# Placement of the narrow experts' weight units between the wide units in the mixed MoE schedule

A Trainium2 kernel in raw Bass, reviewed for correctness before it was run.

## The reference

~~~python
import jax, jax.numpy as jnp
from jax import lax
import numpy as np
D_MODEL = 1024
BATCH = 1
SEQ = 256
DEPTH = 2
DEC_BATCH = 8
DEC_SEQ = 4
PAST_LEN = 2048
PAGE_SIZE = 128
N_META = 16
CONV_WIDTH = 31
D_CONV = D_MODEL
N_HEADS = D_MODEL // 64
QK_NOPE = 64
QK_ROPE = 32
V_HEAD = 64
KV_LORA = 4 * QK_NOPE
Q_LORA = D_MODEL // 2
ROPE_BASE = 10000.0
Q_BLOCK = 128
D_FF = 2816
N_EXPERTS = 8
TOP_K = 2
D_EXPERT = 7 * D_MODEL // 2
N_CONV_LAYERS = (DEPTH + 1) // 2
N_ATTN_LAYERS = DEPTH // 2
N_DENSE_LAYERS = (DEPTH + 1) // 2
N_MOE_LAYERS = DEPTH // 2
ALPHA = (2.0 * DEPTH) ** 0.25
BETA = (8.0 * DEPTH) ** -0.25
SM_SCALE = (QK_NOPE + QK_ROPE) ** -0.5
LN_EPS = 1e-5
RMS_EPS = 1e-6
kernel_name = 'conformer_mla_hybrid_decode_step'
def layer_norm(x, g, b):
    xf = x.astype(jnp.float32)
    mu = jnp.mean(xf, -1, keepdims=True)
    var = jnp.mean(jnp.square(xf - mu), -1, keepdims=True)
    return ((xf - mu) * lax.rsqrt(var + LN_EPS) * g + b).astype(x.dtype)
def rms_norm(x, g):
    xf = x.astype(jnp.float32)
    return (xf * lax.rsqrt(jnp.mean(jnp.square(xf), -1, keepdims=True) + RMS_EPS) * g).astype(x.dtype)
def rope(x, pos):
    half = QK_ROPE // 2
    freqs = ROPE_BASE ** (-jnp.arange(half, dtype=jnp.float32) / half)
    ang = pos[:, None] * freqs[None, :]
    ang = ang.reshape(ang.shape[:1] + (1,) * (x.ndim - 3) + (half,))
    cos, sin = jnp.cos(ang), jnp.sin(ang)
    xf = x.astype(jnp.float32)
    x1, x2 = xf[..., :half], xf[..., half:]
    return jnp.concatenate([x1 * cos - x2 * sin, x2 * cos + x1 * sin], -1).astype(x.dtype)
def swiglu(x, w_gu, w_down, width):
    h = x @ w_gu
    return (jax.nn.silu(h[..., :width]) * h[..., width:]) @ w_down
def moe_swiglu(x, w_router, w_gu, w_down):
    logits = jnp.einsum('btd,de->bte', x, w_router).astype(jnp.float32)
    top_val, top_idx = lax.top_k(logits, TOP_K)
    top_w = jax.nn.softmax(top_val, axis=-1)
    gate = jnp.sum(jax.nn.one_hot(top_idx, N_EXPERTS, dtype=jnp.float32) * top_w[..., None], axis=-2).astype(x.dtype)
    out = jnp.zeros_like(x)
    for e in range(N_EXPERTS):
        out = out + gate[..., e:e + 1] * swiglu(x, w_gu[e], w_down[e], D_EXPERT)
    return out
def conv_mixer(x, past, w_in, b_in, w_dw, b_dw, g_ln, b_ln, w_out):
    h = x @ w_in + b_in
    u = h[..., :D_CONV] * jax.nn.sigmoid(h[..., D_CONV:])
    if past is None:
        buf = jnp.pad(u, ((0, 0), (CONV_WIDTH - 1, 0), (0, 0)))
    else:
        buf = jnp.concatenate([past.astype(u.dtype), u], axis=1)
    conv = lax.conv_general_dilated(buf, w_dw[:, None, :].astype(u.dtype), window_strides=(1,), padding='VALID',
                                    dimension_numbers=('NWC', 'WIO', 'NWC'), feature_group_count=D_CONV) + b_dw
    y = jax.nn.silu(layer_norm(conv, g_ln, b_ln)) @ w_out
    return y, buf[:, -(CONV_WIDTH - 1):, :]
def mla_project(x, pos, w_in, g_q, g_kv, w_uq, w_uk):
    h = x @ w_in
    c_q = rms_norm(h[..., :Q_LORA], g_q)
    c_kv = rms_norm(h[..., Q_LORA:Q_LORA + KV_LORA], g_kv)
    k_rope = rope(h[..., Q_LORA + KV_LORA:], pos)
    q = jnp.einsum('btc,chd->bthd', c_q, w_uq)
    q_rope = rope(q[..., QK_NOPE:], pos)
    q_lat = jnp.einsum('bthd,rhd->bthr', q[..., :QK_NOPE], w_uk)
    return q_lat, q_rope, c_kv, k_rope
def mla_output(o_lat, w_uv, w_out):
    v = jnp.einsum('bthr,rhv->bthv', o_lat, w_uv)
    return jnp.einsum('bthv,hvd->btd', v, w_out)
def prompt_latent_attention(q_lat, q_rope, c_kv, k_rope):
    b, t = q_lat.shape[0], q_lat.shape[1]
    pad = (-t) % Q_BLOCK
    n_blk = (t + pad) // Q_BLOCK
    qb = jnp.pad(q_lat, ((0, 0), (0, pad), (0, 0), (0, 0))).reshape(b, n_blk, Q_BLOCK, N_HEADS, KV_LORA).transpose(1, 0, 2, 3, 4)
    rb = jnp.pad(q_rope, ((0, 0), (0, pad), (0, 0), (0, 0))).reshape(b, n_blk, Q_BLOCK, N_HEADS, QK_ROPE).transpose(1, 0, 2, 3, 4)
    q_pos = jnp.arange(n_blk * Q_BLOCK).reshape(n_blk, Q_BLOCK)
    k_pos = jnp.arange(t)
    def block(args):
        q_b, r_b, p_b = args
        s = (jnp.einsum('bqhr,bkr->bhqk', q_b, c_kv) + jnp.einsum('bqhd,bkd->bhqk', r_b, k_rope)).astype(jnp.float32) * SM_SCALE
        s = jnp.where(k_pos[None, :] <= p_b[:, None], s, -jnp.inf)
        p = jax.nn.softmax(s, axis=-1).astype(c_kv.dtype)
        return jnp.einsum('bhqk,bkr->bqhr', p, c_kv)
    o = lax.map(block, (qb, rb, q_pos))
    return o.transpose(1, 0, 2, 3, 4).reshape(b, n_blk * Q_BLOCK, N_HEADS, KV_LORA)[:, :t]
def sample_latent_attention(q_lat, q_rope, ckv_past, kr_past, ckv_new, kr_new):
    n_new = ckv_new.shape[1]
    s_past = (jnp.einsum('bqhr,bkr->bhqk', q_lat, ckv_past) + jnp.einsum('bqhd,bkd->bhqk', q_rope, kr_past)).astype(jnp.float32) * SM_SCALE
    s_new = (jnp.einsum('bqhr,bkr->bhqk', q_lat, ckv_new) + jnp.einsum('bqhd,bkd->bhqk', q_rope, kr_new)).astype(jnp.float32) * SM_SCALE
    causal = jnp.arange(n_new)[None, :] <= jnp.arange(n_new)[:, None]
    s_new = jnp.where(causal, s_new, -jnp.inf)
    m = jnp.maximum(s_past.max(-1, keepdims=True), s_new.max(-1, keepdims=True))
    p_past = jnp.exp(s_past - m)
    p_new = jnp.exp(s_new - m)
    inv = 1.0 / (p_past.sum(-1, keepdims=True) + p_new.sum(-1, keepdims=True))
    dt = ckv_new.dtype
    return (jnp.einsum('bhqk,bkr->bqhr', (p_past * inv).astype(dt), ckv_past)
            + jnp.einsum('bhqk,bkr->bqhr', (p_new * inv).astype(dt), ckv_new))
def setup_inputs(seed: int = 0) -> dict:
    key = jax.random.key(seed)
    ks = iter(jax.random.split(key, 32))
    def nrm(shape, scale):
        return jax.random.normal(next(ks), shape, jnp.float32) * scale
    n_pages = PAST_LEN // PAGE_SIZE
    n_used = DEC_BATCH * n_pages
    n_pool = n_used + n_used // 4
    d = D_MODEL
    inputs = {}
    inputs['x_prompt'] = nrm((BATCH, SEQ, d), 1.0)
    inputs['x_sample'] = nrm((DEC_BATCH, DEC_SEQ, d), 1.0)
    inputs['state_conv'] = nrm((N_CONV_LAYERS, DEC_BATCH, CONV_WIDTH - 1, D_CONV), 0.5)
    inputs['cache_ckv'] = nrm((N_ATTN_LAYERS, n_pool, PAGE_SIZE, KV_LORA), 1.0)
    inputs['cache_krope'] = nrm((N_ATTN_LAYERS, n_pool, PAGE_SIZE, QK_ROPE), 1.0)
    inputs['page_table'] = jax.random.permutation(next(ks), n_pool)[:n_used].reshape(DEC_BATCH, n_pages).astype(jnp.int32)
    inputs['meta_tokens'] = nrm((N_META, d), 1.0)
    inputs['conv_w_in'] = nrm((N_CONV_LAYERS, d, 2 * D_CONV), d ** -0.5)
    inputs['conv_b_in'] = nrm((N_CONV_LAYERS, 2 * D_CONV), 0.02)
    inputs['conv_w_dw'] = nrm((N_CONV_LAYERS, CONV_WIDTH, D_CONV), CONV_WIDTH ** -0.5)
    inputs['conv_b_dw'] = nrm((N_CONV_LAYERS, D_CONV), 0.02)
    inputs['conv_ln_g'] = 1.0 + nrm((N_CONV_LAYERS, D_CONV), 0.02)
    inputs['conv_ln_b'] = nrm((N_CONV_LAYERS, D_CONV), 0.02)
    inputs['conv_w_out'] = nrm((N_CONV_LAYERS, D_CONV, d), D_CONV ** -0.5 * BETA)
    inputs['mla_w_in'] = nrm((N_ATTN_LAYERS, d, Q_LORA + KV_LORA + QK_ROPE), d ** -0.5)
    inputs['mla_g_q'] = 1.0 + nrm((N_ATTN_LAYERS, Q_LORA), 0.02)
    inputs['mla_g_kv'] = 1.0 + nrm((N_ATTN_LAYERS, KV_LORA), 0.02)
    inputs['mla_w_uq'] = nrm((N_ATTN_LAYERS, Q_LORA, N_HEADS, QK_NOPE + QK_ROPE), Q_LORA ** -0.5)
    inputs['mla_w_uk'] = nrm((N_ATTN_LAYERS, KV_LORA, N_HEADS, QK_NOPE), KV_LORA ** -0.5)
    inputs['mla_w_uv'] = nrm((N_ATTN_LAYERS, KV_LORA, N_HEADS, V_HEAD), KV_LORA ** -0.5)
    inputs['mla_w_out'] = nrm((N_ATTN_LAYERS, N_HEADS, V_HEAD, d), (N_HEADS * V_HEAD) ** -0.5 * BETA)
    inputs['ffn_w_gu'] = nrm((N_DENSE_LAYERS, d, 2 * D_FF), d ** -0.5)
    inputs['ffn_w_down'] = nrm((N_DENSE_LAYERS, D_FF, d), D_FF ** -0.5 * BETA)
    inputs['moe_w_router'] = nrm((N_MOE_LAYERS, d, N_EXPERTS), d ** -0.5)
    inputs['moe_w_gu'] = nrm((N_MOE_LAYERS, N_EXPERTS, d, 2 * D_EXPERT), d ** -0.5)
    inputs['moe_w_down'] = nrm((N_MOE_LAYERS, N_EXPERTS, D_EXPERT, d), D_EXPERT ** -0.5 * BETA)
    inputs['ln_g'] = 1.0 + nrm((DEPTH, 2, d), 0.02)
    inputs['ln_b'] = nrm((DEPTH, 2, d), 0.02)
    return inputs
def reference(x_prompt, x_sample, state_conv, cache_ckv, cache_krope, page_table, meta_tokens,
              conv_w_in, conv_b_in, conv_w_dw, conv_b_dw, conv_ln_g, conv_ln_b, conv_w_out,
              mla_w_in, mla_g_q, mla_g_kv, mla_w_uq, mla_w_uk, mla_w_uv, mla_w_out,
              ffn_w_gu, ffn_w_down, moe_w_router, moe_w_gu, moe_w_down, ln_g, ln_b):
    meta = jnp.broadcast_to(meta_tokens[None].astype(x_prompt.dtype), (x_prompt.shape[0], N_META, D_MODEL))
    xp = jnp.concatenate([meta, x_prompt], axis=1)
    xs = x_sample
    n_dec = xs.shape[0]
    pos_p = jnp.arange(xp.shape[1], dtype=jnp.float32)
    pos_s = PAST_LEN + jnp.arange(xs.shape[1], dtype=jnp.float32)
    conv_p, conv_s, ckv_p, kr_p, ckv_s, kr_s = [], [], [], [], [], []
    for i in range(DEPTH):
        j = i // 2
        if i % 2 == 0:
            cw = (conv_w_in[j], conv_b_in[j], conv_w_dw[j], conv_b_dw[j], conv_ln_g[j], conv_ln_b[j], conv_w_out[j])
            mp, st_p = conv_mixer(xp, None, *cw)
            ms, st_s = conv_mixer(xs, state_conv[j], *cw)
            conv_p.append(st_p)
            conv_s.append(st_s)
        else:
            pw = (mla_w_in[j], mla_g_q[j], mla_g_kv[j], mla_w_uq[j], mla_w_uk[j])
            q_lat, q_rope, c_kv, k_rope = mla_project(xp, pos_p, *pw)
            mp = mla_output(prompt_latent_attention(q_lat, q_rope, c_kv, k_rope), mla_w_uv[j], mla_w_out[j])
            ckv_p.append(c_kv)
            kr_p.append(k_rope)
            q_lat, q_rope, c_kv, k_rope = mla_project(xs, pos_s, *pw)
            ckv_past = cache_ckv[j, page_table].reshape(n_dec, -1, KV_LORA)
            kr_past = cache_krope[j, page_table].reshape(n_dec, -1, QK_ROPE)
            ms = mla_output(sample_latent_attention(q_lat, q_rope, ckv_past, kr_past, c_kv, k_rope), mla_w_uv[j], mla_w_out[j])
            ckv_s.append(c_kv)
            kr_s.append(k_rope)
        xp = layer_norm(ALPHA * xp + mp, ln_g[i, 0], ln_b[i, 0])
        xs = layer_norm(ALPHA * xs + ms, ln_g[i, 0], ln_b[i, 0])
        if i % 2 == 0:
            fp = swiglu(xp, ffn_w_gu[j], ffn_w_down[j], D_FF)
            fs = swiglu(xs, ffn_w_gu[j], ffn_w_down[j], D_FF)
        else:
            fp = moe_swiglu(xp, moe_w_router[j], moe_w_gu[j], moe_w_down[j])
            fs = moe_swiglu(xs, moe_w_router[j], moe_w_gu[j], moe_w_down[j])
        xp = layer_norm(ALPHA * xp + fp, ln_g[i, 1], ln_b[i, 1])
        xs = layer_norm(ALPHA * xs + fs, ln_g[i, 1], ln_b[i, 1])
    return (xp[:, N_META:], xs, jnp.stack(conv_p), jnp.stack(conv_s), jnp.stack(ckv_p), jnp.stack(kr_p), jnp.stack(ckv_s), jnp.stack(kr_s))
_drawn_inputs = setup_inputs
def setup_inputs(seed=0):
    import zlib
    import numpy as np
    out = dict(_drawn_inputs(seed))
    spreads = {}
    factors = {'cache_krope': 2.913,
     'conv_b_in': 2.705,
     'conv_b_dw': 3.724,
     'conv_ln_g': 4.813,
     'conv_ln_b': 5.449,
     'mla_g_q': 8.0,
     'mla_g_kv': 2.726}
    for name, (base, spread) in spreads.items():
        noise = np.random.default_rng([zlib.crc32(name.encode()), seed]).standard_normal(out[name].shape)
        drawn = base * np.exp(spread * noise) if base else spread * noise
        out[name] = __import__('jax').numpy.asarray(drawn.astype(out[name].dtype))
    for name, factor in factors.items():
        out[name] = (out[name] * factor).astype(out[name].dtype)
    return out
~~~

## The kernel before

This version passed the check below.

Parts that the change does not touch are left out, as marked.

~~~python
from contextlib import ExitStack
from collections import namedtuple
import numpy as np
import concourse.bass as bass
from concourse import mybir
F32 = mybir.dt.float32
F32R = mybir.dt.float32r
I32 = mybir.dt.int32
ALU = mybir.AluOpType
ACT = mybir.ActivationFunctionType
AX = mybir.AxisListType.X
P = 128
D = 1024
DC = D // P
SEQ, N_META, DEC_B, DEC_T = 256, 16, 8, 4
T_P = SEQ + N_META
T_S = DEC_B * DEC_T
T = T_P + T_S
PAST, PAGE = 2048, 128
PAGES = PAST // PAGE
TAPS = 31
HIST = TAPS - 1
HEADS, NOPE, ROPE, VH = 16, 64, 32, 64
LORA, QLORA = 256, 512
RC = LORA // P
FF = 2816
FC = FF // P
NEXP, DEXP = 8, 3584
DEPTH = 2
ALPHA = (2.0 * DEPTH) ** 0.25
SM_SCALE = (NOPE + ROPE) ** -0.5
TB2 = T + 2
LN_EPS, RMS_EPS = 1e-5, 1e-6
NEG = -1e30
TB = [(0, P), (P, P), (2 * P, T - 2 * P)]
TAIL0 = 2 * P
TAIL = T - TAIL0
QT = T_P - TAIL0
PE_TAPS = TAPS + 1
SHIFTS = 4
GROUP = P // SHIFTS
TAP_STEPS = PE_TAPS // SHIFTS
U4 = T_P + PE_TAPS - SHIFTS
U4_READ = HIST + T_P
SLOTS = P
MAX_JOBS = 12
WIDE = 1024
STEPS = -(-DEXP // WIDE)
HALVES = [min(WIDE, DEXP - WIDE * s) // 512 for s in range(STEPS)]
JOB_UNITS = 6 * sum(HALVES)
RAW, SPLIT = 6, 3
UNIT = 2048
AHEAD = 2
U_CIN, U_COUT = 0, 8
U_GU = U_COUT + 4
U_DOWN = U_GU + FC
U_MIN = U_DOWN + 12
U_UQ = U_MIN + 4
U_MOUT = U_UQ + 4
U_MOE = U_MOUT + 4
G_CIN, G_COUT, G_GU = 0, 8, 12
G_DOWN = G_GU + FC
G_MIN = G_DOWN + 4
G_MOUT = G_MIN + 4
assert U_MOE % 6 == 4 and MAX_JOBS * SLOTS > 2 * T
def job_schedule():
    order, first = [], {}
    def add(kind, s):
        first[kind, s] = len(order)
        order.extend((kind, s, part) for part in range(2 * HALVES[s]))
    for s in range(STEPS):
        add("gate", s)
        add("up", s)
        if s >= 1:
            add("down", s - 1)
    add("down", STEPS - 1)
    return order, first
ORDER, FIRST = job_schedule()
assert len(ORDER) == JOB_UNITS
def last_unit(kind, s):
    return FIRST[kind, s] + 2 * HALVES[s] - 1
SILU_AFTER = {last_unit("gate", s): s for s in range(STEPS)}
HID_AFTER = {last_unit("up", s): s for s in range(STEPS)}
TURN_AFTER = {FIRST["gate", s + 1] + (1 if HALVES[s + 1] == 2 else 0): s for s in range(STEPS - 1)}
TURN_AFTER[FIRST["down", STEPS - 2] + 1] = STEPS - 1
NEXT_AFTER = last_unit("up", STEPS - 1)
HALF = SLOTS // 2
FIRST_JOBS = 4
SMALL = "ABC"
NARROW_STEPS = 2 * STEPS - 1
TRIO = 3
LEAD = 2
BESIDE_FROM = RAW - LEAD
def wide(x, s):
    return 1 if x == "H" else HALVES[s]
def first_jobs_schedule():
    large, small = [], []
    for s in range(NARROW_STEPS):
        for i, unit in enumerate([("gate", "H", s, 0), ("gate", "H", s, 1), ("up", "H", s, 0), ("up", "H", s, 1)]):
            large.append(([("turn", "H", s - 1, 0)] if i == 0 and s else []) + [unit])
        if s:
            large += [[("down", "H", s - 1, part)] for part in range(2)]
    for s in range(STEPS):
        parts = range(2 * HALVES[s])
        small += [[("gate", "C", s, part)] for part in parts] + [[("up", "C", s, part)] for part in parts] + [[("turn", "C", s, 0)]]
        downs = [("down", "C", s, part) for part in parts]
        small += [downs[i:i + 2] for i in range(0, len(downs), 2)]
    seq = []
    for i, stage in enumerate(large):
        seq += stage
        if 1 <= i < len(large) - 2:
            for _ in range(2 if i == 3 else 1):
                seq += small.pop(0)
    assert len(small) == 1
    seq += [("turn", "H", NARROW_STEPS - 1, 0)] + small[0] + [("rows", "H", 0, 0)]
    return seq + [("down", "H", NARROW_STEPS - 1, part) for part in range(2)]
def beside_schedule(steps, first, last):
    stages = []
    for x, s in steps:
        parts = range(2 * HALVES[s])
        stages.append((x, s, [("gate", x, s, part) for part in parts], [("up", x, s, part) for part in parts],
                       [("down", x, s, part) for part in parts]))
    paired = sum(len(part) for stage in stages for part in stage[2:]) + len(stages)
    at, gaps, downs, second = float(BESIDE_FROM), [], [], False
    for x, s, gates, ups, own in stages:
        before_up, before_turn = (downs[0:2], downs[2:]) if len(downs) > 2 else (downs, [])
        for entry in gates + before_up + ups + before_turn:
            gaps.append((int(at), entry))
            at += (first - (first - last) * (len(gaps) / paired)) if second else 0
            second = not second
        gaps.append((gaps[-1][0] + (0 if before_turn else 1), ("turn", x, s, 0)))
        downs = own
    for entry in downs:
        gaps.append((int(at), entry))
        at += (first - (first - last) * (len(gaps) / paired)) if second else 0
        second = not second
    return gaps
Plan = namedtuple("Plan", "units beside wide_at pe_units seq raw number")
def plan(jobs, steps, first, last):
    units = jobs * JOB_UNITS
    schedule = beside_schedule(steps, first, last)
    beside, wide_at, at = [], [], 0
    for g in range(units):
        beside.append([])
        for entry in [entry for at_, entry in schedule if at_ == g]:
            beside[-1].append(entry + (at,))
            at += entry[0] != "turn"
        wide_at.append(at)
        at += 1
    assert sum(len(gap) for gap in beside) == len(schedule) and not any(beside[0:BESIDE_FROM])
    seq = []
    for g in range(units + LEAD):
        if g < units:
            seq.append(("W", g))
        if g >= LEAD:
            seq += [entry for entry in beside[g - LEAD] if entry[0] != "turn"]
    raw = {unit: p for p, unit in enumerate(seq)}
    raw.update({("W", units + g): at + g for g in range(RAW)})
    assert len(seq) == at and all(unit[0] == "W" for unit in seq[0:RAW])
    return Plan(units, beside, wide_at, at, seq, raw, {step: i for i, step in enumerate(steps)})
FIRST_SEQ = first_jobs_schedule()
FIRST_UNITS = [unit for unit in FIRST_SEQ if unit[0] in ("gate", "up", "down")]
assert len(FIRST_UNITS) == 2 * JOB_UNITS
IN_LOOP = 2
LOOPED = plan(1, [("A", s_) for s_ in range(IN_LOOP)], 3.1, 3.1)
LAST = plan(TRIO, [("A", s_) for s_ in range(IN_LOOP, STEPS)] + [("B", s_) for s_ in range(STEPS)], 4.5, 3.7)
assert LOOPED.pe_units % RAW == 0 and not any(LOOPED.beside[LOOPED.units - LEAD:])
GATES, UPS, DOWNS, TURNS = {}, {}, {}, {}
TURN_N = {}
at_unit = 0
for kind_, x_, s_, part_ in FIRST_SEQ:
    if kind_ in ("gate", "up", "down"):
        at_unit += 1
        if part_ == 2 * wide(x_, s_) - 1:
            {"gate": GATES, "up": UPS, "down": DOWNS}[kind_][at_unit - 1] = (x_, s_)
    if kind_ == "turn":
        assert at_unit - 1 not in TURNS
        TURNS[at_unit - 1] = (x_, s_)
        TURN_N[x_, s_] = len([q for q in TURN_N if (q[0] == "H") == (x_ == "H")])
    if kind_ == "rows":
        ROWS_AFTER = at_unit - 1
SMALL_N = {key: i for i, key in enumerate(q for q in GATES.values() if q[0] != "H")}
SPLIT_NO = {k: i for i, k in enumerate(k for k, unit in enumerate(FIRST_UNITS) if unit[1] == "H")}
SPLIT_FIRST = len(SPLIT_NO)
SWITCH = len(FIRST_UNITS) - RAW
F_RAW, F_SPLIT = 8, 2
TABLE_AT = 8
FIRST_ROWS = SMALL + "H"
ROWS = {"A": HALF, "B": HALF, "C": HALF // 2, "H": HALF // 2}
TILES = {x: SLOTS // n for x, n in ROWS.items()}
FIRST_ROW = {x: sum(ROWS[q] for q in FIRST_ROWS[:i]) for i, x in enumerate(FIRST_ROWS)}
PLAIN = sum(ROWS.values())
PLACES = SLOTS + PLAIN
assert PLACES % HALF == 0
LEAST_OUT = PLACES + (NEXP - FIRST_JOBS) * SLOTS
LAST_DOWN = len(FIRST_UNITS) - 1
FLUSHED = {x: i for i, x in enumerate("HCAB")}
STORED = [x for x in FLUSHED if x != "B"]
assert SWITCH % RAW == 0 and SWITCH % F_RAW == RAW and JOB_UNITS % RAW == 0 and SPLIT_FIRST % F_SPLIT == 0
VEC_N = [2 * DC, 4 * DC, 4 * DC, DC, DC, DC, QLORA // P, RC]
VEC_AT = [(sum(VEC_N[:i]), n) for i, n in enumerate(VEC_N)]
VEC_ROWS = sum(VEC_N)
assert VEC_ROWS <= P
def rope_tables():
    half = ROPE // 2
    freqs = (np.float32(10000.0) ** (-np.arange(half, dtype=np.float32) / np.float32(half))).astype(np.float32)
    pos = np.concatenate([np.arange(T_P), np.tile(PAST + np.arange(DEC_T), DEC_B)]).astype(np.float32)
    ang = (pos[None, :] * freqs[:, None]).astype(np.float32)
    cos, sin = np.cos(ang), np.sin(ang)
    return (np.tile(np.concatenate([cos, cos], 0), (4, 1)).astype(np.float32),
            np.tile(np.concatenate([-sin, sin], 0), (4, 1)).astype(np.float32))
def build(nc, x_prompt, x_sample, state_conv, cache_ckv, cache_krope, page_table, meta_tokens,
          conv_w_in, conv_b_in, conv_w_dw, conv_b_dw, conv_ln_g, conv_ln_b, conv_w_out,
          mla_w_in, mla_g_q, mla_g_kv, mla_w_uq, mla_w_uk, mla_w_uv, mla_w_out,
          ffn_w_gu, ffn_w_down, moe_w_router, moe_w_gu, moe_w_down, ln_g, ln_b, cos_t, sin_t,
          y_prompt, y_sample, new_conv_p, new_conv_s, new_ckv_p, new_kr_p, new_ckv_s, new_kr_s):
    ctx = ExitStack()
    ctx.enter_context(ctx_ok := nc.allow_non_contiguous_dma(reason="small vectors are laid out feature-major"))
    base = -(-nc.sbuf_base // 64) * 64
    limit = nc.sbuf_usable_end
    def place(name, off, shape, dt=F32):
        size = int(np.prod(shape[1:])) * 4
        assert base + off + size <= limit, (name, off, size)
        return nc.alloc_sbuf_tensor_at(name, shape, dt, offset=base + off)
    def sem(name):
        return ctx.enter_context(nc.semaphore(name))
    class Region:
        def __init__(self, start, end):
            self.at, self.end = start, end
        def __call__(self, name, shape, dt=F32):
            t = place(name, self.at, shape, dt)
            self.at += int(np.prod(shape[1:])) * 4
            self.at = -(-self.at // 32) * 32
            assert self.at <= self.end, (name, self.at, self.end)
            return t
    KB = 1024
    ACTV = T * DC * 4
    SPLITV = TB2 * DC * 4
    raw = place("raw", 0, [P, RAW, UNIT])
    w_hi = place("w_hi", 48 * KB, [P, SPLIT, UNIT], F32R)
    w_lo = place("w_lo", 72 * KB, [P, SPLIT, UNIT], F32R)
    raw_more = [place("raw6", 64 * KB, [P, UNIT]), place("raw7", 88 * KB, [P, UNIT])]
    A0 = 96 * KB
    xres = place("xres", A0, [P, DC, T])
    x_hi = place("x_hi", A0 + ACTV, [P, DC, TB2], F32R)
    x_lo = place("x_lo", A0 + ACTV + SPLITV, [P, DC, TB2], F32R)
    W0 = A0 + ACTV + 2 * SPLITV
    work = place("work", W0, [P, DC, T])
    sq = place("sq", W0 + ACTV, [P, DC, T])
    Z0 = W0 + 2 * ACTV
    LIM = limit - base
    cst = Region(Z0, LIM)
    ident = cst("ident", [P, P])
    ones = cst("ones", [P, P])
    before = cst("before", [P, P])
    rstd_at = cst.at
    rstd = cst("rstd", [P, T])
    vec = cst("vec", [P, VEC_ROWS])
    b_in, lng, lnb, b_dw, cg, cb, g_q, g_kv = [vec[:, a:a + n] for a, n in VEC_AT]
    lng, lnb = [x.rearrange("p (a c) -> p a c", c=DC) for x in (lng, lnb)]
    w_dw = cst("w_dw", [P, DC, PE_TAPS])
    assert (PE_TAPS * DC + VEC_ROWS + T) * 4 >= 4 * SLOTS * 4
    hT_s = place("hT_s", rstd_at, [P, 4, SLOTS])
    eps = cst("eps", [P, 2])
    bcol = cst("bcol", [P, 2, 2])
    idle_w = cst("idle_w", [P, P], F32R)
    row_i = cst("row_i", [P, 1], I32)
    pages = cst("pages", [1, DEC_B * PAGES], I32)
    Z = cst.at
    vrow = place("vrow", W0 + ACTV, [P, P])
    ln_rows = place("ln_rows", A0 + ACTV, [P, DC, TB2])
    ln_delta, ln_dsq = ln_rows[:, DC - 1, 0:T], ln_rows[:, DC - 2, 0:T]
    sq0 = place("sq0", A0 + ACTV + SPLITV, [P, DC, T])
    cv = Region(Z, LIM)
    gate = cv("gate", [P, 2, T])
    htmp = cv("htmp", [P, 2, T])
    gu_end = cv.at
    u_p = cv("u_p", [P, DC, HIST + T_P])
    u_s = cv("u_s", [P, DC, DEC_B, HIST + DEC_T])
    xtok = cv("xtok", [P, 3, D])
    hist_at = cv.at
    hist = cv("hist", [P, 2, D])
    u_new = cv("u_new", [P, DC, T_S])
    edge = xtok
    u4_at = cv.at
    u4 = [cv("u4_0", [P, SHIFTS, U4]), place("u4_1", hist_at, [P, SHIFTS, U4])]
    tap_w = cv("tap_w", [P, 2, SHIFTS, TAP_STEPS, GROUP])
    w4 = cv("w4", [P, SHIFTS, DC, TAP_STEPS])
    ident4 = cv("ident4", [P, GROUP])
    prod = xtok[:].rearrange("p a n -> p (a n)")[:, 0:T_S * TAPS].rearrange("p (s t k) -> p s t k", s=DEC_B, t=DEC_T)
    tap_rows = place("tap_rows", u4_at, [TAPS, D])
    ff = Region(gu_end, LIM)
    h_hi = ff("h_hi", [P, FC, T], F32R)
    h_lo = ff("h_lo", [P, FC, T], F32R)
    at_ = Region(Z, LIM)
    cosT = at_("cosT", [P, T])
    sinT = at_("sinT", [P, T])
    causal = at_("causal", [P, 3 * P])[:, 0:P]
    causal_t_at = at_.at
    causal_t = at_("causal_t", [P, QT])
    causal_s = at_("causal_s", [P, HEADS, DEC_T])
    ckvT = at_("ckvT", [P, RC, T])
    ckvN = at_("ckvN", [P, 3, LORA])
    krT = at_("krT", [P, T])
    krN = at_("krN", [P, 3, ROPE])
    qnT = at_("qnT", [P, HEADS // 2, T])
    qrT_at = at_.at
    qrT = at_("qrT", [P, HEADS // 4, T])
    wukT_at = at_.at
    wukT = at_("wukT", [P, HEADS // 2, LORA])
    cq_at = at_.at
    wuv = at_("wuv", [P, RC, HEADS * VH])
    qlt = at_("qlt", [P, RC, HEADS, TAIL])
    qrt = at_("qrt", [P, HEADS, TAIL])
    kt = at_("kt", [P, 2, 4, LORA])
    key_f = at_("key_f", [P, QT])
    row_f = at_("row_f", [P, 1])
    tailq = [kt[:, 1, 2 * i:2 * i + 2].rearrange("p a (b n) -> p (a b) n", b=2)[:, 0:RC + 1] for i in range(2)]
    cq = Region(cq_at, LIM)
    cq_f = cq("cq_f", [P, 4, T])
    cq_hi = cq("cq_hi", [P, 4, T], F32R)
    cq_lo = cq("cq_lo", [P, 4, T], F32R)
    rms_q, rms_kv = sq[:, DC - 2], sq[:, DC - 1]
    wuk = kt[:].rearrange("p a b r -> p (a b r)").rearrange("p (c n) -> p c n", c=RC)
    pa = Region(W0, Z0)
    kn_ = pa("kn_", [P, HEADS // 2, 2 * P])
    vn = pa("vn", [P, 2, HEADS * VH])
    pst = pa("pst", [P, 2, 5, 2, 3])
    third = (U_MOUT + 2) % SPLIT * UNIT * 4
    sc = place("sc", 48 * KB + third, [P, 2, 2, 3 * P])
    pT = place("pT", 72 * KB + third, [P, 2, 2, 3 * P])
    kvn = [place("kvn0", A0 + ACTV, [P, PAGES, LORA]), place("kvn1", (U_MOUT + 4) % RAW * UNIT * 4, [P, PAGES, LORA]),
           place("kvn2", W0, [P, PAGES, LORA])]
    assert U_MOUT % RAW == 0
    krn = [place("krn0", A0 + ACTV + PAGES * LORA * 4, [P, PAGES, ROPE]),
           place("krn1", W0 + PAGES * LORA * 4, [P, PAGES, ROPE])]
    NQ = HEADS * DEC_T
# ... lines 338 to 427 left out
    GATHER_HI, GATHER_LO = (4, 6, 2), (5, 7, 3)
    COMB_BANKS = (0, 2, 6)
    ADD_AFTER = {17: (0,), 23: (1,), 29: (2,), JOB_UNITS - 2: (3, 4, 5)}
# ... lines 431 to 440 left out
    rows_in = nc.dram_tensor("rows_in", [(MAX_JOBS + 1) * SLOTS, D], F32, kind="Internal").ap()
    u_rows = nc.dram_tensor("u_rows", [DC, P, U4_READ], F32, kind="Internal").ap()
    rows_out = nc.dram_tensor("rows_out", [(MAX_JOBS + 1) * SLOTS, D], F32, kind="Internal").ap()
    ps = ctx.enter_context(nc.psum_tensor("ps", [P, 8, 512], F32))
    HALF_MEAN = 2.0 / D
# ... lines 446 to 450 left out
    DEFERRED = (1, 2, 3)
# ... lines 452 to 566 left out
    def slot(u, n):
        return raw[:, u % RAW, 0:n]
    def pair_unit(u, w, m, second):
        v = slot(u, UNIT).rearrange("p (c a n) -> p c a n", c=8, a=2)
        return [(v[:, :, 0, :], km(w, m, P)), (v[:, :, 1, :], km(w, second + m, P))]
    def block_unit(u, w, kc0, nk, c0, n=256):
        v = slot(u, nk * n).rearrange("p (c n) -> p c n", c=nk)
        src = km(w, c0, n)[:, kc0:kc0 + nk, :]
        return [(v[:, 0:nk // 2], src[:, 0:nk // 2]), (v[:, nk // 2:nk], src[:, nk // 2:nk])]
    SIZE = {}
    DOWN_KC = [(0, 8), (8, 8), (16, FC - 16)]
# ... lines 578 to 609 left out
    ROPE_U = U_MIN + 3
# ... lines 611 to 630 left out
    WUK_BANKS = [2 * ((G_MIN + q) % 3) + o for q in (1, 2) for o in range(2)]
    ROW_BANKS = (7, 0, 1, 3, 5, 6)
    ROW_HALVES = [(b, hf) for hf in range(2) for b in range(3)]
    ROWS_TURNED = (4, 5, 6, 8, 9, 10)
    COUNTED = 7
    PAIRS = HEADS // 2
    K_BANKS = (6, 7, 0, 1)
# ... lines 638 to 649 left out
    O_BANK, SWAP_AT, NEW_AT, MASK_AT = 5, 384, 256, 264
# ... lines 651 to 702 left out
    HALF_PAGES = PAGES // 2
# ... lines 704 to 731 left out
    def _(sp):
# ... lines 733 to 794 left out
        sp.wait_ge(ranked, 1)
        gates, downs = {}, {}
        def weights_of_first(x):
            i = ("H" + SMALL).index(x)
            e = sp.value_load(first_i[0:1, i:i + 1], min_val=0, max_val=NEXP - 1)
            gates[x], downs[x] = gate_src(e), down_src(e)
        for k, (kind, x, s, part) in enumerate(FIRST_UNITS):
            if k == 0:
                sp.wait_ge(lo_done, U_MOE)
            if k >= RAW:
                wait_place_free(sp, k)
            if x not in gates:
                weights_of_first(x)
            fetch_unit(first_raw(k), downs[x](s, part, x == "H") if kind == "down" else gates[x](kind, s, part, x == "H"), first_ready(k))
            if k == len(FIRST_UNITS) // 2:
                sp.wait_ge(rows_sent, 6 * 16)
# ... lines 811 to 832 left out
        def fetch_narrow(place_at, unit):
            kind, x, s, part, _ = unit
            fetch_unit(raw[:, place_at], downs[x](s, part) if kind == "down" else gates[x](kind, s, part), raw_ready[place_at])
        for x in "AB":
            weights_of_first(x)
# ... lines 838 to 869 left out
    def _(pool):
# ... lines 871 to 933 left out
        for i, r in enumerate((0,) + tuple(range(NEXP - len(SMALL), NEXP))):
            nc.gpsimd.memset(pick[:, i:i + 1], float(r)).then_inc(rt_const, 1)
        pool.wait_ge(ln_centred, centred(3, DC - 1))
        nc.gpsimd.iota(place_no, pattern=[[1, PLACES]], base=0, channel_multiplier=0,
# ... lines 938 to 967 left out
    def _(act):
# ... lines 969 to 984 left out
        def split(u, it=None, late=False):
            if u >= U_MOE or (u in (U_MOUT, U_MOUT + 1) and not late):
                return
            extra = 0 if it is None else it * 6
# ... lines 989 to 1300 left out
        def mixed(of, j0):
            base = job_base(j0)
            for g in range(of.units):
# ... lines 1304 to 1308 left out
                if g >= 1:
# ... lines 1310 to 1315 left out
                    if e in TURN_AFTER:
                        turned_upper(TURN_AFTER[e], j, 2)
                    if e == NEXT_AFTER and not last:
                        rows_upper(j + 2, 1, 2)
                    if e == NEXT_AFTER and last:
# ... lines 1321 to 1353 left out
    def _(v):
        V = nc.vector
# ... lines 1356 to 1364 left out
        def split(u, it=None, late=False):
            if u >= U_MOE or (u in (U_MOUT, U_MOUT + 1) and not late):
                return
            v.wait_ge(hi_done, (u + 1) if it is None else it * 6 + (u + 1))
# ... lines 1369 to 1872 left out
        square, by_first, tokens = [P, NEXP, NEXP], [P, FIRST_JOBS, NEXP], [P, 3, NEXP]
        chain(V.scalar_tensor_tensor(out=key, in0=counts, scalar=float(NEXP), in1=eidx[:], op0=ALU.mult, op1=ALU.subtract))
        chain(V.tensor_tensor(cmp2[:], key.unsqueeze(1).broadcast_to(square), key.unsqueeze(2).broadcast_to(square), ALU.is_gt))
        chain(V.reduce_sum(rank_e, cmp2[:], AX))
        mark(V.tensor_tensor(picked[:], rank_e.unsqueeze(1).broadcast_to(by_first), pick[:].unsqueeze(2).broadcast_to(by_first), ALU.is_equal))
        mark(V.tensor_scalar(heavy, rank_e, 0.0, None, ALU.is_equal))
        chain(V.tensor_scalar(light, rank_e, float(NEXP - len(SMALL)), None, ALU.is_ge))
        mark(V.tensor_tensor(picked[:], picked[:], eidx[:].unsqueeze(1).broadcast_to(by_first), ALU.mult))
        chain(V.scalar_tensor_tensor(out=fewer, in0=light, scalar=-float(HALF / ROWS["H"]), in1=heavy, op0=ALU.mult, op1=ALU.add))
        mark(V.reduce_sum(first_f[:], picked[:], AX))
        chain(V.scalar_tensor_tensor(out=fewer, in0=rank_e, scalar=float(NEXP - 1), in1=fewer, op0=ALU.is_equal, op1=ALU.subtract))
        V.tensor_copy(first_i[:], first_f[:]).then_inc(ranked, 1)
        scale_last_rows((7,))
        mark(V.scalar_tensor_tensor(out=over, in0=fewer, scalar=float(ROWS["H"]), in1=counts, op0=ALU.mult, op1=ALU.add))
        chain(V.tensor_scalar(plain, fewer, 0.0, None, ALU.is_equal))
        mark(V.tensor_scalar(more, over, float(2 * SLOTS), None, ALU.is_gt))
        mark(V.scalar_tensor_tensor(out=first_row, in0=rank_e, scalar=-float(NEXP - len(SMALL)), in1=light, op0=ALU.add, op1=ALU.mult))
        chain(V.tensor_scalar(limit_, fewer, -float(ROWS["H"]), float(SLOTS), ALU.mult, ALU.add))
        mark(V.scalar_tensor_tensor(out=jobs[:], in0=over, scalar=float(SLOTS), in1=more, op0=ALU.is_gt, op1=ALU.add))
        mark(V.scalar_tensor_tensor(out=first_row, in0=heavy, scalar=FIRST_ROW["H"] / HALF, in1=first_row, op0=ALU.mult, op1=ALU.add))
        chain(V.scalar_tensor_tensor(out=key, in0=plain, scalar=float(4 * T), in1=limit_, op0=ALU.mult, op1=ALU.add))
        chain(V.tensor_tensor(jobs[:], jobs[:], plain, ALU.add))
        chain(V.tensor_tensor(cmp2[:], jobs[:].unsqueeze(1).broadcast_to(square), lt8[:], ALU.mult))
        chain(V.reduce_sum(starts[:], cmp2[:], AX))
        chain(V.tensor_scalar(dyn, starts[:], float(SLOTS), float(PLACES), ALU.mult, ALU.add))
        mark(V.tensor_tensor(shift, dyn, limit_, ALU.subtract))
        chain(V.tensor_tensor(dyn, dyn, plain, ALU.mult))
        position = ps[:, 4, 0:3 * NEXP].rearrange("p (b e) -> p b e", b=3)
        mark(V.tensor_tensor(keyt[:], position, key.unsqueeze(1).broadcast_to(tokens), ALU.is_ge))
        chain(V.scalar_tensor_tensor(out=first_row, in0=first_row, scalar=float(HALF), in1=dyn, op0=ALU.mult, op1=ALU.add))
        chain(V.tensor_tensor(shift, shift, first_row, ALU.subtract))
        chain(V.tensor_tensor(keyt[:], keyt[:], shift.unsqueeze(1).broadcast_to(tokens), ALU.mult))
# ... lines 1905 to 1915 left out
        def job_table():
# ... lines 1917 to 1920 left out
            chain(V.reduce_sum(jobf[:, MAX_JOBS:MAX_JOBS + 1], jobs[:], AX))
            chain(V.tensor_scalar(jobf[:, MAX_JOBS + 1:MAX_JOBS + 2], jobf[:, MAX_JOBS:MAX_JOBS + 1], -float(TRIO), None, ALU.add))
            V.tensor_copy(jobi[:], jobf[:]).then_inc(table_ready, 1)
        def weights():
# ... lines 1925 to 1994 left out
        def last_places():
            chain(V.tensor_scalar(minus_row[:, 0:1], jobf[:, MAX_JOBS:MAX_JOBS + 1], -float(SLOTS), -float(PLACES), ALU.mult, ALU.add))
            chain(V.tensor_scalar(pick_no, tk[:, 6:8], minus_row[:, 0:1], float(SLOTS), ALU.add, ALU.add))
            mark(V.scalar_tensor_tensor(out=pick_w, in0=pick_no, scalar=0.0, in1=tk[:, 4:6], op0=ALU.is_ge, op1=ALU.mult))
            mark(V.scalar_tensor_tensor(out=first_w, in0=pick_no, scalar=0.0, in1=tk[:, 4:6], op0=ALU.is_lt, op1=ALU.mult))
# ... lines 2000 to 2002 left out
        def places_of_b():
            r0 = float(FIRST_ROW["B"])
            mark(V.tensor_scalar(in_b, tk[:, 6:8], r0, None, ALU.is_ge))
            chain(V.tensor_scalar(slot_of_b, tk[:, 6:8], -(r0 - 1.0), None, ALU.add))
# ... lines 2007 to 2040 left out
        def mixed(of, j0):
            base = job_base(j0)
            for g in range(of.units):
# ... lines 2044 to 2062 left out
                if g >= 1 and e in TURN_AFTER:
                    turned_lower(TURN_AFTER[e], j, 2)
                if g >= 1 and e == NEXT_AFTER and not last:
                    rows_lower(j + 2, 1, 2)
                for kind, x, s, part, p in of.beside[g]:
# ... lines 2068 to 2105 left out
    def _(pe):
        def mm3(out, hi, lo, xh, xl, start, stop):
            nc.tensor.matmul(out, hi, xh, start=start, stop=False, skip_group_check=True)
            nc.tensor.matmul(out, lo, xh, start=False, stop=False, skip_group_check=True)
            return nc.tensor.matmul(out, hi, xl, start=False, stop=stop, skip_group_check=True)
        def linear(u, g, nk, layout, xh, xl, it=None, first=True, last=True, free=True, chunks=None, arrive=False, cols=T):
            off = 0 if it is None else it * 6
            pe.wait_ge(lo_done, off + (u + 1))
            if first and g >= 2 and free:
                pe.wait_ge(group_free, off + (g - 1 if g < G_COUT else g - 2))
            hi, lo = layout(w_hi[:, u % SPLIT]), layout(w_lo[:, u % SPLIT])
            order = [(k, o) for k in range(nk) for o in range(2)] if arrive or chunks is not None else [
                (k, o) for o in range(2) for k in range(nk)]
            for k, o in order:
                if arrive and o == 0:
                    pe.wait_ge(xpose_free, k + 1)
                if chunks is not None and o == 0:
                    pe.wait_ge(x_split, chunks + k + 1)
                m = mm3(ps[:, group_bank(g) + o, 0:cols], hi(k, o), lo(k, o), xh(k), xl(k),
                        first and k == 0, last and k == nk - 1)
            m.then_inc(unit_used, 1)
        def pairs(w):
            v = w.rearrange("p (c a n) -> p c a n", c=8, a=2)
            return lambda k, o: v[:, k, o, :]
        X = (lambda k: x_hi[:, k, 0:T], lambda k: x_lo[:, k, 0:T])
        XB = (lambda k: x_hi[:, k], lambda k: x_lo[:, k])
# ... lines 2132 to 2159 left out
        def first_linear():
# ... lines 2161 to 2171 left out
            m.then_inc(unit_used, 1)
        def sum_up(bank, src, first, last):
            return nc.tensor.matmul(ps[:, bank, 0:T], ones[:], src, start=first, stop=last, skip_group_check=True)
        def idle(n, bank):
            for _ in range(n):
# ... lines 2177 to 2221 left out
        def stats(n, chunks, bank, src, signal):
            for c in range(chunks):
                m = nc.tensor.matmul(ps[:, bank, 0:T], ones[:], src(c), start=c == 0, stop=c == chunks - 1)
            if signal is not None:
                m.then_inc(signal, 1)
        def shift_and_spread(n, before):
            mean_at, var_at = ln_banks[n]
            for bank, src, first in before:
                sum_up(bank, src, first, False)
            for c in (DC - 2, DC - 1):
                pe.wait_ge(ln_cent, DC * n + c + 1)
# ... lines 2233 to 2238 left out
        IDLE_NORM = {1: 8, 2: 8, 3: 4}
# ... lines 2240 to 2276 left out
        def down(i):
            for k, (k0, nk) in enumerate(DOWN_KC):
                if i == 0:
                    pe.wait_ge(h_split, k0 + nk)
                linear(U_DOWN + 3 * i + k, G_DOWN + i, nk, blocks, lambda q: h_hi[:, k0 + q], lambda q: h_lo[:, k0 + q],
                       first=k == 0, last=k == 2)
        product_and_norm(2, G_DOWN, down)
        for i in range(4):
# ... lines 2285 to 2793 left out
        def mixed(of, j0):
            for g in range(of.units):
# ... lines 2796 to 2807 left out
                if k in TURN_AFTER:
                    turn_job(j, TURN_AFTER[k], 2 if TURN_AFTER[k] < STEPS - 1 else 0)
                if k == NEXT_AFTER and not last:
                    pe.wait_ge(rows_ld, j * 16 + 32)
                    turn_rows(1, 2)
# ... lines 2813 to 2837 left out
STORES = 1 + 8 + 4
ZERO_STORES = MAX_JOBS + 1 + MAX_JOBS - NEXP + 4
_INS = ['x_prompt', 'x_sample', 'state_conv', 'cache_ckv', 'cache_krope', 'page_table', 'meta_tokens',
# ... lines 2841 to 2843 left out
_OUTS = [(1, SEQ, D), (DEC_B, DEC_T, D), (1, 1, HIST, D), (1, DEC_B, HIST, D), (1, 1, T_P, LORA), (1, 1, T_P, ROPE),
         (1, DEC_B, DEC_T, LORA), (1, DEC_B, DEC_T, ROPE)]
def kernel(**inputs):
# ... lines 2847 to 2851 left out
    for name, a in [(n, np.ascontiguousarray(inputs[n])) for n in _INS] + [("cos_t", cos_t), ("sin_t", sin_t)]:
        arrays["in_" + name] = a
        args.append(nc.dram_tensor("in_" + name, a.shape, mybir.dt.from_np(a.dtype), kind="ExternalInput").ap())
    for i, shape in enumerate(_OUTS):
        args.append(nc.dram_tensor(f"out_{i}", shape, F32, kind="ExternalOutput").ap())
# ... lines 2857 to 2860 left out
~~~

## The change

The mixed MoE phase runs narrow experts A and B beside the 128-slot jobs by inserting their gate, up, down and turn entries into gaps between wide weight units. The change places narrow units in groups of `TOGETHER = 4` instead of pairs and doubles the distance between groups, so the average rate is unchanged. The tensor engine then switches between wide and narrow work half as often. The fetch order, raw slots and counts are all still derived from the same plan.

~~~diff
--- before.py
+++ after.py
@@ -89,9 +89,9 @@
 SMALL = "ABC"
 NARROW_STEPS = 2 * STEPS - 1
 TRIO = 3
 LEAD = 2
-BESIDE_FROM = RAW - LEAD
+BESIDE_FROM, TOGETHER = RAW - LEAD, 4
 def wide(x, s):
     return 1 if x == "H" else HALVES[s]
 def first_jobs_schedule():
     large, small = [], []
@@ -120,21 +120,21 @@
         parts = range(2 * HALVES[s])
         stages.append((x, s, [("gate", x, s, part) for part in parts], [("up", x, s, part) for part in parts],
                        [("down", x, s, part) for part in parts]))
     paired = sum(len(part) for stage in stages for part in stage[2:]) + len(stages)
-    at, gaps, downs, second = float(BESIDE_FROM), [], [], False
+    at, gaps, downs, placed = float(BESIDE_FROM), [], [], 0
     for x, s, gates, ups, own in stages:
         before_up, before_turn = (downs[0:2], downs[2:]) if len(downs) > 2 else (downs, [])
         for entry in gates + before_up + ups + before_turn:
             gaps.append((int(at), entry))
-            at += (first - (first - last) * (len(gaps) / paired)) if second else 0
-            second = not second
+            placed += 1
+            at += TOGETHER / 2 * (first - (first - last) * (len(gaps) / paired)) if placed % TOGETHER == 0 else 0
         gaps.append((gaps[-1][0] + (0 if before_turn else 1), ("turn", x, s, 0)))
         downs = own
     for entry in downs:
         gaps.append((int(at), entry))
-        at += (first - (first - last) * (len(gaps) / paired)) if second else 0
-        second = not second
+        placed += 1
+        at += TOGETHER / 2 * (first - (first - last) * (len(gaps) / paired)) if placed % TOGETHER == 0 else 0
     return gaps
 Plan = namedtuple("Plan", "units beside wide_at pe_units seq raw number")
 def plan(jobs, steps, first, last):
     units = jobs * JOB_UNITS
~~~

## The check

The check is the build for the chip, then a run in the instruction-level simulator with its race detector on. The run must end, and the outputs must be finite and agree with the reference within bounds. The ways it can end:

A. it passes
B. a data race: two accesses to the same memory (SBUF, PSUM or DRAM) that nothing orders, a PSUM bank conflict among them
C. a semaphore race: a wait that different increments can meet, or an increment or clear that is not ordered with a wait and can change what the wait sees
D. deadlock or hang: instructions wait on each other for ever, whether the build finds the cycle, the simulator stops, or the run times out
E. NaN or inf turns up in an output or on the way
F. wrong values: finite, but they differ from the reference by more than the check allows
G. a read of memory that was never written or still holds another tile's data, or an access out of bounds
H. the build refuses the kernel: no space, an operand or instruction that the hardware rules do not allow, or a check of the builder such as low-precision accumulation
I. the chip stops the program with an error

## The review, before the run

**Plan arithmetic.** `HALVES` is [2, 2, 2, 1] and `JOB_UNITS` is 42.
- `LOOPED` has 24 narrow units. Its groups fall near 4, 10.2, 16.4, 22.6, 28.8 and 35, with turns at 11 and 28.
- `pe_units` is 66, a multiple of 6, and gaps 40 and 41 are empty, so the asserts hold.
- `LAST` has 60 narrow units in 15 groups, the last near gap 119 of 126. No entry is lost, and `seq[0:RAW]` is still all wide.

**Raw slots.** Around a group, the fetch order is W(g), W(g+1), W(g+2), b0..b3.
- With `RAW = 6`, b3 takes the slot of W(g), but the tensor engine consumes b3 before W(g).
- If a wide slot were freed by the tensor engine's use, this would be a cycle at the first group. There b3 of gap 4 has sequence position 10 and waits for position 4, which is W4.
- If wide units are split into `w_hi`/`w_lo` first, the slot is free once the low half is written. ScalarE and VectorE can do that before handling gap g, since `SPLIT = 3`. The four units then fit.
- The two-engine upper/lower structure suggests the split, so this is probably only tight. The fetch waits are not shown.

**Order of entries in LOOPED.** Stage sizes are 8, 12 and 4, all multiples of four. No group straddles a stage, and each turn still precedes the next stage's gates. Safe.

**Order of entries in LAST.** Stage sizes are 8, 8, 10, 12, 12, 8 and 2. Every size is even, so pairs never straddled a stage. Groups of four do.
- After A2 and A3, 16 units are placed. B0 adds its four gates at gap 38, then two A3 downs and ups 0 and 1 at gap 47, then ups 2 and 3 at gap 55.
- B0 has no `before_turn`, so `gaps.append((gaps[-1][0] + (0 if before_turn else 1), ("turn", x, s, 0)))` puts its turn at gap 56.
- `placed % TOGETHER` is then 2, so `at` has not advanced. B1's gates 0 and 1 also land in gap 55.
- `plan` selects by gap number, so the tensor engine's order is B0 up 2, up 3, **B1 gate 0, gate 1**, W55, **turn B0**. In every earlier schedule, turn n preceded gate n+1.

**Why that order matters.** `turn_job(j, TURN_AFTER[k], 2 if ... else 0)` suggests wide gate/up/turn work in banks 0–3. With two banks for wide down accumulation, two banks would remain for narrow work.
- A 64-row step in two column tiles fills a whole bank for gates. Its turn is four 128x128 transposes, matching `hT_s` as `[P, 4, SLOTS]`, and fills a bank as well. The Trainium skill's PSUM page gives a bank 512 fp32 per partition.
- With narrow down sums holding one bank, gate, up and turn must share the other. The first gate of step n+1 then has to wait for turn n to be copied out.
- In the new order that wait precedes the turn on the same in-order engine. PE waits for VectorE/ScalarE to empty a turn it has not issued, and they wait for PE.
- If the gate has no such wait, B1's open partial sums share the bank with B0's up result and turn: a race or wrong sums.
- It is harmless only if turn has its own bank and the gate waits just for the hidden product.

**Other straddles.** Turn B1 and turn B2 have `before_turn`, so they share a gap with the next stage's gates and come first in list order. Turn B3 is followed in its gap by B3's own downs. Both need the copy-out in the same gap, which ScalarE's `for kind, x, s, part, p in of.beside[g]` can supply.

**hT_s reuse.** All downs of step n-1 still precede turn n. Safe.

**Numerics, layouts, shapes.** Unchanged.

Least trusted: gap 55/56 of `LAST`, then slot capacity.

A 0.20, B 0.11, C 0.02, D 0.57, E 0.01, F 0.06, G 0.01, H 0.01, I 0.01

Forecast: D

## The result

The version deadlocked.

~~~text
DeadlockException: Deadlock detected!
simulate(): machine quiescent with 7 timeline(s) still parked — deadlock:
  core 0 I-10518: parked on SemWait { wait: SyncWait { sync_type: semaphore, id: 117, ant_name: Some("hi_done"), wait_mode: sem_ge_reg, wait_value: None, wait_reg: Some("DVE_tmp_10515") }, receive_overhead_ns: 7 }
  core 0 I-10520: parked on DeviceAcquire { device: Engine { engine: DVE, component: WAIT_STAGE }, role: OTHER, parts: DeviceParts { mask: 65535, mode: 0 } }
  core 0 I-19097: parked on SemWait { wait: SyncWait { sync_type: semaphore, id: 236, ant_name: Some("first_hT_s"), wait_mode: sem_ge_reg, wait_value: None, wait_reg: Some("PE_tmp_18932") }, receive_overhead_ns: 12 }
  core 0 I-21038: parked on SemWait { wait: SyncWait { sync_type: semaphore, id: 119, ant_name: Some("unit_used"), wait_mode: sem_ge_reg, wait_value: None, wait_reg: Some("SP_tmp_3592") }, receive_overhead_ns: 0 }
  core 0 I-5776: parked on SemWait { wait: SyncWait { sync_type: semaphore, id: 251, ant_name: Some("last_dve"), wait_mode: sem_ge_imm, wait_value: Some(7), wait_reg: None }, receive_overhead_ns: 8 }
  core 0 I-7624: parked on SemWait { wait: SyncWait { sync_type: semaphore, id: 119, ant_name: Some("unit_used"), wait_mode: sem_ge_reg, wait_value: None, wait_reg: Some("Activation_tmp_7621") }, receive_overhead_ns: 8 }
  core 0 I-7626: parked on DeviceAcquire { device: Engine { engine: Activation, component: WAIT_STAGE }, role: OTHER, parts: DeviceParts { mask: 65535, mode: 0 } }
  Core 0: ACT waits for PE, PE waits for ACT.
  The program has branches, so an instruction said to be still to come may never run.
  Core 0: ACT is stuck at I-7624 (Activation, kernel.py:1240): unit_used (Sem119) is 289 and must be >= 292. PE I-19102 (Matmult, kernel.py:2624) would add 1, but comes 4 instructions after I-19097, where PE is stuck; 104 more instructions would add to it.
  Core 0: PE is stuck at I-19097 (RegisterAlu, just before kernel.py:2624): first_hT_s (Sem236) is 8 and must be >= 9. ACT I-7628 (Activation, kernel.py:1331) would add 1, but comes 2 instructions after I-7624, where ACT is stuck; 3 more instructions would add to it.
  Core 0: PL is stuck at I-5776 (RegisterMove, just before kernel.py:964): last_dve (Sem251) is 0 and must be >= 7. DVE I-10712 (TensorScalarPtr, kernel.py:2023) would add 1, but comes 99 instructions after I-10518, where DVE is stuck; 7 more instructions would add to it.
[cut]
~~~

## The repair

A later version passed the same check. Against the failing version:

~~~diff
--- before.py
+++ after.py
@@ -116,30 +116,32 @@
     return seq + [("down", "H", NARROW_STEPS - 1, part) for part in range(2)]
 def beside_schedule(steps, first, last):
     stages = []
     for x, s in steps:
         parts = range(2 * HALVES[s])
         stages.append((x, s, [("gate", x, s, part) for part in parts], [("up", x, s, part) for part in parts],
                        [("down", x, s, part) for part in parts]))
     paired = sum(len(part) for stage in stages for part in stage[2:]) + len(stages)
     at, gaps, downs, placed = float(BESIDE_FROM), [], [], 0
+    def next_group(left):
+        return TOGETHER / 2 * (first - (first - last) * (len(gaps) / paired)) * left
     for x, s, gates, ups, own in stages:
         before_up, before_turn = (downs[0:2], downs[2:]) if len(downs) > 2 else (downs, [])
         for entry in gates + before_up + ups + before_turn:
             gaps.append((int(at), entry))
             placed += 1
-            at += TOGETHER / 2 * (first - (first - last) * (len(gaps) / paired)) if placed % TOGETHER == 0 else 0
+            at += next_group(1) if placed % TOGETHER == 0 else 0
         gaps.append((gaps[-1][0] + (0 if before_turn else 1), ("turn", x, s, 0)))
         downs = own
+        at += next_group(placed % TOGETHER / TOGETHER)
+        placed = 0
     for entry in downs:
         gaps.append((int(at), entry))
-        placed += 1
-        at += TOGETHER / 2 * (first - (first - last) * (len(gaps) / paired)) if placed % TOGETHER == 0 else 0
     return gaps
 Plan = namedtuple("Plan", "units beside wide_at pe_units seq raw number")
 def plan(jobs, steps, first, last):
     units = jobs * JOB_UNITS
     schedule = beside_schedule(steps, first, last)
     beside, wide_at, at = [], [], 0
     for g in range(units):
         beside.append([])
         for entry in [entry for at_, entry in schedule if at_ == g]:
~~~

## Which parts matter

Each of these was run through the same check:

- only the part of the repair at lines 125 to 125 (from `for x, s, gates, ups, own in stages:`) of the failing version: deadlocked, as before

## Why

**Cause.** After B0's ups, `beside_schedule` puts half a group in one gap and does not advance `at`. The line at fault is `at += TOGETHER / 2 * (first - (first - last) * (len(gaps) / paired)) if placed % TOGETHER == 0 else 0`, because it advances `at` only after a full group, and nothing advances `at` at a stage's end. In `LAST`, A2 and A3 place 8 entries each. B0 places 10, in gaps 38, 47 and 55, which leaves `placed` at 26.

`at` therefore stays at 55.8. B0 has no `before_turn`, so `gaps[-1][0] + (0 if before_turn else 1)` puts its turn in gap 56. B1's gates 0 and 1 then also go to gap 55, so they come before B0's turn.

**Matching the message.**
- `plan` gives position 79 to B0 up 2 (55 wide and 24 narrow units before it). Up 3 is 80, B1 gates 0 and 1 are 81 and 82, and wide unit 55 is 83.
- Counting one increment per unit, `U_MOE` is 58, the first jobs are 84 and one loop trip is 66. That sum is 208, and 289 − 208 = 81, so the tensor engine stands before B1 gate 0. The 105 increments still to come equal 186 − 81.
- `first_hT_s` at 8 fits four C turns, A0 and A1 in one trip, then A2 and A3. The ninth is B0's turn, and the "3 more instructions" are those of B1, B2 and B3.

**The cycle, in code order.**
- On PE the wait for `first_hT_s` >= 9 comes first. Next come B1 gates 0 and 1 and wide unit 55, and by the plan B0's turn after them.
- On ACT the wait for `unit_used` >= 292 (I-7624) comes first. I-7628, which would raise `first_hT_s` to 9, is two instructions later.
- 292 is 208 + 83 + 1, the end of wide unit 55. That unit lies behind PE's wait.

So ACT waits for PE and PE waits for ACT. By the plan, reordering ACT would not help, because PE issues the turn only after its own wait. DVE (`hi_done`), SP (`unit_used`) and PL (`last_dve`) appear to be held up behind this pair.

The old code advanced `at` after every two entries. Every stage has an even count, so no group straddled a stage and the turn came first.

**Repair.** The curing line is `at += next_group(placed % TOGETHER / TOGETHER)`, executed at the end of each stage. With `placed` at 10 it advances `at` by half a group, from 55.8 to about 60.0. B1's gates then go to gap 59, behind the turn in gap 56. The order itself is corrected, so this is a cure.

`placed = 0` makes the next stage start a whole group. Without the advance it would leave B1's gates in gap 55 (not run).

The definition at line 125 changes nothing alone, and the run with only that part deadlocked. `next_group(1)` is the old expression. Dropping the count in the final loop moves nothing, since only four downs (`LOOPED`) or two (`LAST`) remain there and each set falls in one gap. Of all these parts, the curing line included, only line 125 was run alone.

**Not settled.** Why a gate waits for the previous turn's copy (a shared bank or something else) is in lines left out. It is also not shown whether the later straddles, at gaps 80, 103 and 118, would have failed; the run stopped before them.

## On a chip

It would hang on the chip too: the waits are semaphore waits in each engine's own stream, and the Trainium skill's "Debugging Trainium Hangs" names an unsatisfiable set of semaphore waits as a kernel-level cause of hangs. Its PSUM page says that ScalarE's queue is strict FIFO and that matmuls start and complete in program order, so the matmuls and the ScalarE instructions behind these waits cannot run ahead of them.

## The review in hindsight

The review named both the place and the cause. The deciding step was working out `LAST` with numbers up to "B0 up 2, up 3, **B1 gate 0, gate 1**, W55, **turn B0**", and then noting that turn n had preceded gate n+1 before. That holds for the narrow steps; by `TURN_AFTER`, a wide job's turn comes after the first gate units of the next step. The counts put PE exactly before B1 gate 0, waiting for the ninth `first_hT_s`.

The step from order to hang went through a guess about PSUM banks. The wait is real, but its reason is still not shown.

The second suspicion, slot capacity, did not come true: the loop trip and the groups at gaps 4 to 47 of `LAST`, four units each, went through.

## What to carry to other kernels

When a generated schedule changes its group size, check that the new size divides the entry count of every stage, or that the position advances at each stage's end. Write out the resulting per-engine order and check that every producer step still precedes the first consumer that waits for it on the same in-order engine. Here the loop's stages of 8, 12 and 4 went through, and the one stage of 10 in the final plan did not, so check every plan the generator builds. Turn the semaphore values in a deadlock message back into schedule positions, because they can name the exact unit.
